# A change to a kernel

A Trainium2 kernel in raw Bass. Each change is traced through the code before it is run; then its result is given, and at the end why.

## The inputs

From the reference program:

~~~python
D_MODEL = 1024
BATCH = 1
SEQ = 512
DEPTH = 1
GRID_W = 64
CTX_LEN = 256
N_HEADS_NA = 8
HEAD_DIM_NA = 64
WIN_H = 8
WIN_W = 16
NA_QCOLS = 16
NA_KCOLS = 32
N_HEADS_MLA = 8
MLA_Q_RANK = 768
MLA_KV_RANK = 256
MLA_NOPE_DIM = 64
MLA_ROPE_DIM = 32
MLA_V_DIM = 64
D_FF = 2816
ROPE_BASE = 10000.0
RMS_EPS = 1e-6
ATTN_QBLOCK = 128
N_MOD = 9
HALF_STEP = 0.5
NA_WIDTH = N_HEADS_NA * HEAD_DIM_NA
MLA_QK_DIM = MLA_NOPE_DIM + MLA_ROPE_DIM
IN_SPLITS = (NA_WIDTH, 2 * NA_WIDTH, 3 * NA_WIDTH, 3 * NA_WIDTH + MLA_Q_RANK,
             3 * NA_WIDTH + MLA_Q_RANK + MLA_KV_RANK,
             3 * NA_WIDTH + MLA_Q_RANK + MLA_KV_RANK + MLA_ROPE_DIM)
IN_COLS = IN_SPLITS[-1] + 2 * D_MODEL
PLE_DIM = 256
ML_HEADS = 4
ML_DQK = 128
ML_DV = 256
ML_CONV = 4
ML_CHUNK = 64
SW_Q_HEADS = 16
SW_KV_HEADS = 4
SW_HEAD_DIM = 64
SW_WINDOW = 128
D_FF_2 = 4 * D_MODEL
EPS = 1e-6
ML_QK_W = ML_HEADS * ML_DQK
ML_V_W = ML_HEADS * ML_DV
SW_Q_W = SW_Q_HEADS * SW_HEAD_DIM
def setup_inputs(seed=0):
    out = dict(first_inputs(seed))
    for name, value in second_inputs(seed + 1).items():
        if name != "x":
            out[name + "_2"] = value
    return out
def setup_inputs(seed=0):
    import zlib
    import numpy as np
    out = dict(_drawn_inputs(seed))
    spreads = {}
    factors = {'norm_g': 4.601,
     'b_gate': 3.954,
     'g_q_lora': 8.0,
     'g_kv_lora': 8.0,
     'rpb': 8.0,
     'mlstm_norm_g_2': 4.099,
     'sinks_2': 36.306,
     'norm_ple_g_2': 35.088}
    for name, (base, spread) in spreads.items():
        noise = np.random.default_rng([zlib.crc32(name.encode()), seed]).standard_normal(out[name].shape)
        drawn = base * np.exp(spread * noise) if base else spread * noise
        out[name] = jnp.asarray(drawn.astype(out[name].dtype))
    for name, factor in factors.items():
        out[name] = (out[name] * factor).astype(out[name].dtype)
    return out
~~~

## The kernel

This version passes the check below. Parts that the changes do not touch are left out, as marked.

~~~python
from contextlib import ExitStack
import numpy as np
import concourse.bass as bass
from concourse import mybir
F32 = mybir.dt.float32
ALU = mybir.AluOpType
ACT = mybir.ActivationFunctionType
AX = mybir.AxisListType
P = 128
D = 1024
KC = D // P
S = 512
CTX = 256
T = S + CTX
# ... lines 15 to 17 left out
GRID_W, GRID_H = 64, 8
N_BLK, Q_COLS, K_COLS, WIN_W = 4, 16, 32, 16
K_START = [min(max(j * Q_COLS - WIN_W // 2, 0), GRID_W - K_COLS) for j in range(N_BLK)]
NA_HEADS, NA_D = 8, 64
ML_Q_RANK, ML_KV_RANK, NOPE, ROPE, V_D = 768, 256, 64, 32, 64
QK_D = NOPE + ROPE
QR, KVR = ML_Q_RANK // P, ML_KV_RANK // P
FF = 2816 // P
FF2 = 4 * D // P
RPB_H, RPB_W = 15, 31
BIAS_W = K_COLS + Q_COLS
X_HEADS, X_DK, X_DV = 4, 128, 256
SW_HEADS, SW_KV, SW_D, SW_W = 16, 4, 64, 128
RING = 4
UNIT = 16 * P
# ... lines 33 to 64 left out
HALF = S // 2
PHASE = 8
UP2 = [SEQ["up2a"] + f if f < 16 else SEQ["up2c"] + f - 16 for f in range(FF)]
# ... lines 68 to 93 stand in the diff
        out[name] = at
        at += n
    return out, at
PARAM, N_PARAM = _places([("b_ada", 2 * N_MOD * KC), ("norm_g", 2 * 6 * KC), ("b_gate", 2 * KC), ("g_q", QR),
# ... lines 98 to 103 left out
NA_S = (0, 1, 6)
SCALE1, SCALE2, SCALE3, GATE1, GATE2, GATE3 = range(6)
OG_IN = ((2,), (3, 4), (5,), (6, 7))
def build(nc, xT, cB, w_ada, params, consts, weights, rpb, pT, out):
    with ExitStack() as ctx:
        def sb(name, n):
            return ctx.enter_context(nc.sbuf_tensor(name, [P, n], F32))
        def sem(name):
            return ctx.enter_context(nc.semaphore(name))
        def view(t, at, a, b):
            return t[:, at:at + a * b].rearrange("p (a b) -> p a b", a=a)
        bank = ctx.enter_context(nc.psum_tensor("banks", [P, 8, 512], F32))
        x_t = sb("residual", KC * T)
        h_t = sb("normed", KC * T)
        big = sb("big", 20736)
        ring = sb("weight_ring", RING * UNIT)
        sq_t = sb("scratch_a", 2 * T)
        tmp_t = sb("scratch_b", 2 * T)
# ... lines 122 to 124 left out
        bias_t = sb("rpb_rows", NA_HEADS * GRID_H * BIAS_W)
# ... lines 126 to 130 left out
        bm_t = sb("bias_mask", 2 * 256)
        p_sb = sb("p_embed", 2 * S)
        X = view(x_t, 0, KC, T)
        H = view(h_t, 0, KC, T)
        SQ = view(sq_t, 0, 2, T)
        TMP = view(tmp_t, 0, 2, T)
# ... lines 137 to 147 left out
        def con(name, i, n, rows=P):
            return cst[0:rows, CONST[name] + i:CONST[name] + i + n]
        ident, ones = con("ident", 0, P), con("ones", 0, P)
        eps = par("eps")
        HID = view(big, 0, FF, T)
        QA = view(big, 0, 4, S)
        KA = view(big, 2048, 4, T)
        VA = view(big, 5120, 4, N_BLK * 256 + CTX)
        CQ = view(big, 10240, QR, S)
        CKV = view(big, 13312, KVR, T)
        KR = big[:, 14848:14848 + T]
        VN = view(big, 15616, 10, 512)
        KM = view(big, 2048, NA_HEADS, T)
        OM = view(big, 8192, 4, S)
        QM = view(big, 15616, NA_HEADS, S)
        VM = view(big, 10240, 6, 512)
# ... lines 164 to 172 stand in the diff
            return [bias_t[:, (5 * s + i) * HALF:(5 * s + i + 1) * HALF] for i in range(5)]
        QK = view(big, 0, 8, S)
        VX = view(big, 4096, 4, 1024)
        QS = view(big, 8192, 8, S)
        KS = view(big, 12288, SW_KV, S)
        VS = view(big, 14336, 4, 256)
        YA = view(big, 15360, 8, S)
# ... lines 180 to 184 left out
        unit_begun = sem("unit_begun")
        inputs_landed, rpb_landed, stored = sem("inputs_landed"), sem("rpb_landed"), sem("output_stored")
        N_LOADS = 4
        dve_c = sem("dve_chain")
        def stages(count, name, *signals):
            shared = {s: sem(f"{name}_{s}") for s in signals}
            return [dict(shared, base=i * KC, turn=i) for i in range(count)]
        def st(name, *signals):
            return stages(1, name, *signals)[0]
        ada = st("ada", "c_landed", "silu", "landed0", "landed1", "landed2", "landed3", "pair_landed0", "pair_landed1", "done", "got")
# ... lines 195 to 205 stand in the diff
        ana = st("att_na", "s", "bias", "biased", "max", "exp", "norm", "t", "tc", "pv", "oc")
        amla = st("att_mla", "s", "max", "exp", "norm", "t", "tc", "pv", "oc")
        asw = st("att_sw", "s", "biased", "max", "exp", "norm", "t", "tc", "pv", "oc")
# ... lines 209 to 214 left out
        gate = st("gates", "pre", "exp", "lf", "soft", "rows", "cols", "ready")
        ml = st("mlstm", "bcast", "minus_m", "diag", "e", "s", "w", "used", "acc", "floor", "num", "sq", "ssq", "root", "head")
        og = st("ogate", "done", "act", "gate", "free")
# ... lines 218 to 223 stand in the diff
            return rows.rearrange("p (r w) -> p r w", w=GRID_W)[:, :, first:first + K_COLS]
        def q_blocks(b):
            dst = QA[:, b, :].rearrange("p (j r c) -> p r j c", j=N_BLK, r=GRID_H)
# ... lines 227 to 232 left out
        def slot(n, at=0, k=UNIT):
            base = (n % RING) * UNIT + at
            return ring[:, base:base + k]
        def zones(v):
            return [bank[:, 3 * (v % 2) + i, 0:HALF] for i in range(3)]
# ... lines 238 to 241 left out
        def _(sp):
# ... lines 243 to 250 left out
            def load_pair(n, part, o, half, at, tiles):
# ... lines 252 to 254 left out
                dst = slot(n, 0, src.shape[0] * tiles * P).rearrange("p (u f) -> p u f", u=src.shape[0])
# ... lines 256 to 281 left out
        def _(pe):
            def begin(n, i=0):
                pe.wait_ge(landed[n % RING], i * 16 + 16 * (n // RING + 1))
            def mm(o, w, r, start, stop, first=False):
                ins = nc.tensor.matmul(o, w, r, start=start, stop=stop)
                if first:
                    ins.then_inc(unit_begun, 1)
                return ins
            def sum_squares(g, k, parts, banks, count=KC):
                pe.wait_ge(g["sq"], g["base"] + k + 1)
                for (a, b, _), n in zip(parts, banks):
                    last = nc.tensor.matmul(bank[:, n, 0:b - a], ones, SQ[:, k % 2, a:b],
                                            start=(k == 0), stop=(k == count - 1))
                return last
# ... lines 296 to 309 left out
            def out_chunks(g, free, n, i, o0, tiles, rhs, parts, per_unit, sums=None, peel=False):
                unit = -1
                for j in range(2):
                    if not (peel):
                        pe.wait_ge(free, o0 + (g["base"] + j - 1))
                    for t in range(tiles):
                        at = j * tiles + t
                        new = at // per_unit != unit
                        unit = at // per_unit
                        if new:
                            begin(n + unit, i)
                        for a, b, c in parts:
# ... lines 322 to 384 stand in the diff
                nc.tensor.matmul(bank[:, 6, :], ones, SQA[:, S:2 * S], start=False, stop=False)
                pe.wait_ge(g["done"], 4 * g["turn"] + 4)
                nc.tensor.matmul(bank[:, 6, :], ones, SQB[:, 0:S], start=False, stop=False)
                nc.tensor.matmul(bank[:, 6, :], ones, SQB[:, S:2 * S], start=False, stop=True).then_inc(g["used"], 1)
            def out_projection(g, free, name, tiles, rhs, parts, per_unit, sums):
                units = 2 * tiles // per_unit
                out_chunks(g, free, SEQ[name], 0, 0, tiles, rhs, parts, per_unit, sums, peel=True)
                if units == RING:
                    rounds(pe, 1, KC // 2, lambda i: out_chunks(g, free, SEQ[name], i, 2 * i, tiles, rhs, parts,
                                                                per_unit, sums))
                else:
# ... lines 396 to 402 stand in the diff
                    if o >= 2:
                        pe.wait_ge(g["free"], g["base"] + o - 1)
                    for q, rows in ((0, branch_a), (1, branch_b)):
# ... lines 406 to 577 left out
                      mla_values, 2, (4, 5), 2, 4)
            pe.wait_ge(amla["oc"], NA_HEADS)
            merged(mrg1, "merge1", 4, QA, OM)
# ... lines 581 to 592 stand in the diff
                n = SEQ["qk_m"] + b // 2
                if b % 2 == 0:
                    begin(n)
                if b >= 4:
                    pe.wait_ge(conv["mixed"], b - 3)
                for k in range(KC):
                    if b == 0:
                        pe.wait_ge(nmix["ready"], k + 1)
# ... lines 601 to 674 left out
            for h in range(X_HEADS):
# ... lines 676 to 701 left out
                for v in range(2):
                    pe.wait_ge(ml["sq"], 2 * h + v + 1)
# ... lines 704 to 706 left out
                    og_chunk(b)
            pe.wait_ge(ml["root"], X_HEADS)
            pe.wait_ge(og["act"], 8)
# ... lines 710 to 723 stand in the diff
                n = SEQ["ple"] + o
                s = o % 2
                begin(n)
                if o >= 2:
                    pe.wait_ge(ple["free"], o - 1)
                for k in range(KC):
                    if o == 0:
                        pe.wait_ge(nple["ready"], nple["base"] + k + 1)
# ... lines 732 to 740 left out
        def _(act):
# ... lines 742 to 754 left out
            def root(g, parts, banks, signal, features):
# ... lines 756 to 779 left out
            def down_out(g, o, j, parts, peeled):
# ... lines 781 to 786 left out
                for a, b, c in parts:
                    dst = H[:, o, a:b] if isinstance(o, int) else \
# ... lines 789 to 791 left out
            def down(g, parts):
# ... lines 793 to 797 left out
            def fast_snap(v):
                s1 = tmps(v % 2)[0]
                act.wait_ge(prod, 7 * v + 1)
# ... lines 801 to 821 stand in the diff
                    if m >= 1:
                        squares(v0, m - 1, rows, g)
                squares(v0, 3, rows, g)
            def squares(v0, m, rows, g):
                act.wait_ge(took, 5 * (v0 + m + 1))
# ... lines 827 to 872 left out
            def proj_out(b):
# ... lines 874 to 881 left out
                dst = KR[0:m, :] if b == 20 else (KA if b < 8 else CKV)[:, b % 4 if b < 12 else b - 18, :]
# ... lines 883 to 917 left out
            for h in range(NA_HEADS):
                act.wait_ge(gen["k"], h + 1)
                A(KM[0:NOPE, h, 0:S], bank[0:NOPE, 2 * (h % 2), :], ACT.Copy)
                A(KM[0:NOPE, h, S:T], bank[0:NOPE, 2 * (h % 2) + 1, 0:CTX], ACT.Copy).then_inc(gen["kc"], 1)
# ... lines 922 to 927 left out
            act.wait_ge(amla["pv"], NA_HEADS * 4)
            merge_gates(mrg1, True)
            act.wait_ge(mrg1["free"], KC)
# ... lines 931 to 945 stand in the diff
            norm(nmix, LAT, None)
            for b in range(8):
                act.wait_ge(conv["mixed"], b + 1)
                A(QK[:, b, :], TMP5[:, b % 2, :], ACT.Silu).then_inc(conv["ready"], 1)
            for b in range(0, 20, 2):
                act.wait_ge(prj2["done"], b + 1)
                if b < 8:
                    A(VX[:, 0:2, (b // 2) * 256:(b // 2 + 1) * 256],
                      bank[:, b % 4, :].rearrange("p (t n) -> p t n", t=2), ACT.Copy).then_inc(prj2["act"], 1)
# ... lines 955 to 1012 left out
                A(OG[b], OG[b], ACT.Sigmoid).then_inc(og["gate"], 1)
            act.wait_ge(ml["head"], X_HEADS)
            merge_gates(mrg2, False)
# ... lines 1016 to 1032 stand in the diff
                if o < KC:
                    act.wait_ge(ple["done"], o + 1)
                    if o >= 2:
                        act.wait_ge(nfin["xnew"], nfin["base"] + o - 1)
                    A(TMP5[:, o % 2, :], bank[:, 2 * (o % 2), :], ACT.Sigmoid).then_inc(ple["gate"], 1)
                if o >= 1:
                    k = o - 1
                    act.wait_ge(nfin["xnew"], nfin["base"] + k + 1)
                    if k >= 2:
                        act.wait_ge(nfin["sq_used"], nfin["base"] + k - 1)
# ... lines 1043 to 1045 left out
        def _(dve):
            V = nc.vector
            chain = [0]
# ... lines 1049 to 1052 left out
            def mark(ins):
                chain[0] += 1
                ins.then_inc(dve_c, 1)
                return chain[0]
            def norm(g, parts, scale, shifted):
                dve.wait_ge(g["root"], g["turn"] + len(parts))
                width = parts[-1][1]
# ... lines 1060 to 1064 left out
            def post_norm(g, parts, gate_row):
                dve.wait_ge(g["y_root"], len(parts))
                width = parts[-1][1]
# ... lines 1068 to 1100 left out
            def ada_add(m, n, acc):
                if isinstance(m, int):
                    dst, bias = mods_t[:, m:m + n], par("b_ada", m, n)
                else:
                    dst, bias = mods_t[:, bass.ds(m, n)], prm[:, bass.ds(m + PARAM["b_ada"], n)]
# ... lines 1106 to 1113 left out
            def product(g, f, j, parts):
                def hid(a, b):
                    return HID[:, f, a:b] if isinstance(f, int) else \
                        HID[:, bass.ds(f, 1), a:b].rearrange("p o t -> p (o t)")
                n = len(parts)
                dve.wait_ge(g["act"], n * f + 1)
                if n == 2:
                    V.tensor_tensor(hid(0, S), TMP[:, j, 0:S], bank[:, 3 * j + 1, :], ALU.mult)
                    dve.wait_ge(g["act"], n * f + 2)
                    V.tensor_tensor(hid(S, T), TMP[:, j, S:T], bank[:, 3 * j + 2, CTX:2 * CTX],
# ... lines 1124 to 1143 stand in the diff
                dve.wait_ge(dve_c, chain[0])
                dve.wait_ge(prod, 7 * v + 2)
                dve.wait_ge(snap, v + 1)
                V.tensor_tensor(u2, zb, s1, ALU.add).then_inc(took, 1)
                dve.wait_ge(prod, 7 * v + 4)
                V.tensor_tensor(u3, zb, s1, ALU.add).then_inc(took, 1)
                dve.wait_ge(took, 5 * v + 2)
                V.tensor_tensor(last22, zc, u3, ALU.add).then_inc(took, 1)
                dve.wait_ge(took, 5 * v + 3)
            def fast_c21(v, dst):
                dve.wait_ge(prod, 7 * v + 6)
                V.tensor_tensor(dst, zones(v)[1], tmps(v % 2)[0], ALU.add).then_inc(took, 1)
# ... lines 1156 to 1161 stand in the diff
                if f >= 2:
                    dve.wait_ge(hid, f - 1)
                fast_heads(v, x22)
                fast_c21(v, u3)
                dve.wait_ge(took, 5 * v + 4)
# ... lines 1167 to 1175 stand in the diff
                dve.wait_ge(took, 5 * v + 5)
# ... lines 1177 to 1182 stand in the diff
                fast_c12(v, Y2[:, o, :])
            def down_add(v, o, old1, old2, new1, new2):
                _, u2, u3, x22, _ = tmps(v % 2)
                fast_heads(v, x22)
                link(V.tensor_tensor(u2, u2, old2[:, o, :], ALU.add))
                mark(V.tensor_tensor(new2[:, o + 1, :], x22, old2[:, o + 1, :], ALU.add))
                dve.wait_ge(prod, 7 * v + 5)
                mark(V.tensor_tensor(new1[:, o, :], zones(v)[0], old1[:, o, :], ALU.add))
                fast_c21(v, u3)
                dve.wait_ge(took, 5 * v + 4)
                mark(V.tensor_tensor(new1[:, o + 1, :], u3, old1[:, o + 1, :], ALU.add))
                fast_c12(v, new2[:, o, :])
# ... lines 1195 to 1202 stand in the diff
                def body(i):
                    for j in range(2):
                        residual_add(g, done, 2 * i + j, j)
                rounds(dve, 0, KC // 2, body)
            def merge(g, dst):
                for o in range(KC):
                    s = o % 2
                    dve.wait_ge(g["gate"], 2 * (g["base"] + o) + 1)
                    mark(V.tensor_tensor(SQ5[:, s, :], SQ5[:, s, :], bank[:, 4 * s + 2, :], ALU.mult))
                    dve.wait_ge(g["gate"], 2 * (g["base"] + o) + 2)
# ... lines 1213 to 1255 left out
            dve.wait_ge(ada["got"], 1 + KC + 28)
            mark(gate_coef(GATE1, 2, 0.5, 1))
            mark(scale_coef(SCALE2, 4, 2))
# ... lines 1259 to 1264 stand in the diff
            for b in range(1, 21, 2):
                dve.wait_ge(proj["done"], b + 1)
                s = b % 3
                if b < 4:
                    dst, src = q_blocks(b)
                    V.tensor_scalar(dst, src, NA_D ** -0.5, None, ALU.mult).then_inc(proj["dve"], 1)
                elif 8 <= b < 12:
                    for dst, src in v_blocks(b):
                        ins = V.tensor_copy(dst, src)
                    ins.then_inc(proj["dve"], 1)
                elif 12 <= b < 18:
                    V.tensor_copy(CQ[:, b - 12, :], bank[:, 2 * s, :]).then_inc(proj["dve"], 1)
                else:
                    dst = (KA if b < 8 else CKV)[:, b % 4 if b < 12 else b - 18, :]
# ... lines 1279 to 1283 left out
            def na_maxima(u):
                dve.wait_ge(ana["bias"], u + 1)
                ins = V.tensor_tensor(bank[:, NA_S[u % 3], 0:256], bank[:, NA_S[u % 3], 0:256],
# ... lines 1287 to 1297 left out
            def na_take(h):
                e = NA_D * (h % 2)
                dst = QA[e:e + NA_D, h // 2, :].rearrange("p (r j c) -> p j r c", r=GRID_H, j=N_BLK)
# ... lines 1301 to 1333 left out
            def mla_maxima(u):
                s = u % 2
                V.tensor_reduce(stat_col(u, 0), bank[:, 2 * s:2 * s + 2, :].rearrange("p a b -> p (a b)")[:, 0:T],
                                AX.X, ALU.max, negate=True).then_inc(amla["max"], 1)
            def mla_take(h):
                e = V_D * (h % 2)
# ... lines 1340 to 1370 stand in the diff
            norm(nmix, LAT, plain("mix_g"), False)
            for b in range(8):
                dve.wait_ge(conv["raw"], b + 1)
                if b >= 2:
                    dve.wait_ge(conv["ready"], b - 1)
                acc = TMP5[:, b % 2, :]
                link(V.tensor_scalar(acc, bank[:, b % 4, :], par("conv", 4 * b + 3), None, ALU.mult))
                for back in range(1, 4):
                    ins = V.scalar_tensor_tensor(acc[:, back:S], bank[:, b % 4, 0:S - back],
# ... lines 1380 to 1383 left out
            for b in range(1, 20, 2):
# ... lines 1385 to 1391 left out
                elif b == 17:
                    for q in range(4):
                        ins = V.tensor_copy(KS[64 * (q // 2):64 * (q // 2) + 64, 2 + q % 2, :],
# ... lines 1395 to 1405 left out
            def sw_maxima(u):
                s, pair, lo = u % 2, u // 4, (P if u % 4 == 0 else 0)
                rows = bank[:, 2 * s:2 * s + 2, lo:256]
# ... lines 1409 to 1436 left out
            V.tensor_tensor(ROWS[0:4, 4, :], ROWS[0:4, 3, :], ROWS[0:4, 5, :], ALU.add).then_inc(gate["rows"], 1)
            dve.wait_ge(gate["cols"], 1)
            V.tensor_copy(ACOL, bank[:, 7, 0:16].rearrange("p (c h) -> p c h", c=4)).then_inc(gate["ready"], 1)
            for h in range(X_HEADS):
# ... lines 1441 to 1466 left out
                for v in range(2):
                    ins = V.scalar_tensor_tensor(YA[:, 2 * h + v, :], YA[:, 2 * h + v, :], par("mlstm_g", 2 * h + v),
# ... lines 1469 to 1471 left out
                ins.then_inc(ml["head"], 1)
            for b in range(8):
                dve.wait_ge(og["gate"], b + 1)
                if b == 0:
                    dve.wait_ge(ml["head"], X_HEADS)
                V.tensor_tensor(YA[:, b, :], YA[:, b, :], OG[b], ALU.mult).then_inc(og["free"], 1)
            merge(mrg2, MR2)
# ... lines 1479 to 1511 stand in the diff
            for o in range(KC):
                s = o % 2
                dve.wait_ge(ple["gate"], o + 1)
                V.tensor_tensor(TMP5[:, s, :], TMP5[:, s, :], bank[:, 2 * s + 1, :], ALU.mult).then_inc(ple["free"], 1)
                dve.wait_ge(ple["free"], o + 1)
                V.tensor_tensor(X[:, o, 0:S], X[:, o, 0:S], TMP5[:, s, :], ALU.add).then_inc(nfin["xnew"], 1)
            norm(nfin, LAT, plain("final_g"), False)
        @block.gpsimd
        def _(pool):
            for k in range(0, 2 * KC, 4):
                at = (k + KC) % (2 * KC)
# ... lines 1523 to 1537 left out
            for u in range(NA_HEADS * N_BLK):
# ... lines 1539 to 1541 left out
                at = K_START[j] - Q_COLS * j + Q_COLS
                nc.gpsimd.tensor_tensor(bm_t[:, 256 * (u % 2):256 * (u % 2) + 256].rearrange("p (a k) -> p a k", a=8),
                                        BIAS[:, h, :, at:at + K_COLS], con("na_mask", j * K_COLS, K_COLS).unsqueeze(1)
# ... lines 1545 to 1552 stand in the diff
                    pool.wait_ge(prod, 7 * (v - 1))
                T(w[2], a11, a21, ALU.subtract).then_inc(sums_c, 1)
                T(w[0], a21, a22, ALU.add)
                pool.wait_ge(sums_c, 2 * v + 1)
                T(w[1], a22, w[2], ALU.subtract).then_inc(sums_c, 1)
                pool.wait_ge(sums_c, 2 * v + 2)
                T(w[3], a12, w[1], ALU.subtract).then_inc(sums, 1)
# ... lines 1560 to 1572 left out
def _weights(i):
    out = np.zeros((N_UNITS, P, UNIT), np.float32)
    def put(name, units):
        units = units.reshape(units.shape[0], P, -1)
# ... lines 1577 to 1581 left out
    def down(w):
# ... lines 1583 to 1647 left out
        at = NOPE + axis * 2 * half
# ... lines 1649 to 1699 left out
~~~

## The check

Each version is built for the chip and then run in the instruction-level simulator with its race detector on. The run must end, and the outputs must be finite and agree with the reference within bounds. A version can fail by a data race, a semaphore race, a deadlock, NaN or inf, wrong values, a read of memory that it has not written, or a refusal by the build. The simulator fills memory that was never written with NaN and refuses most reads of bytes that still belong to an earlier tile. The race detector takes semaphore waits and drains, with what follows from them, as order. Queue order serves between TensorE's matmuls and transposes, except in the row-tile case below; on another engine it does not order a compute instruction's write after an earlier compute instruction's read, whatever the distance. It also counts as data races, when nothing orders them, two engines on one PSUM bank and 32-partition quadrant, reads included; two matmuls from different row tiles of one tiling mode into one bank and quadrant; and two Pool instructions in which different Q7 cores both read or both write the same 16 partitions, the cores being counted from each operand's start partition. A wait on an engine's compute instruction covers its earlier compute instructions. Most reads of SBUF or PSUM bytes last written under another tensor's name are refused, padding included.

## Change 1, to the kernel above

~~~diff
--- before.py
+++ after.py
@@ -68,26 +68,32 @@
 UP3 = [SEQ["up3a"] + j if j < 8 else SEQ["up3b"] + j - 8 if j < 12 else SEQ["up3c"] + j - 12 for j in range(16)]
 DOWN2 = [SEQ["down2a"], SEQ["down2b"], SEQ["down2c"]]
 DOWN3 = [SEQ["down3a"], SEQ["down3b"], SEQ["down3c"], SEQ["down3d"]]
-FFN2 = [("up", 0, 8), ("up", 8, 16), ("down", 0, 4), ("up", 16, 22), ("down", 1, 4), ("down", 2, 3)]
-FFN3 = [("up", 0, 4), ("up", 4, 8), ("down", 0, 4), ("up", 8, 12), ("down", 1, 4), ("up", 12, 16), ("down", 2, 4),
-        ("down", 3, 4)]
-V_FFN2, V_FFN3 = 0, FF + 12
-V_UP2 = [0, 8, 20]
-V_DOWN2 = [16, 26, 30]
-V_UP3 = [34, 38, 46, 54]
-V_DOWN3 = [42, 50, 58, 62]
-V_END = 66
+FAST = []
+def _fast(n, kp, copied):
+    FAST.append((n, kp, copied))
+    return len(FAST) - 1
+def _ups(units, a, b):
+    return {f: _fast(units[f], 4, True) for f in range(a, b)}
+def _downs(units, i, kp, copied):
+    return [_fast(units[i] + m, kp, copied) for m in range(4)]
+V_UP2 = _ups(UP2, 1, 16)
+V_DOWN2 = [_downs(DOWN2, 0, 4, True)]
+V_UP2.update(_ups(UP2, 16, FF))
+V_DOWN2 += [_downs(DOWN2, 1, 4, False), _downs(DOWN2, 2, 3, False)]
+V_FFN3 = len(FAST)
+V_UP3 = _ups(UP3, 1, 8)
+V_DOWN3 = [_downs(DOWN3, 0, 4, False)]
+V_UP3.update(_ups(UP3, 8, 12))
+V_DOWN3.append(_downs(DOWN3, 1, 4, False))
+V_UP3.update(_ups(UP3, 12, 16))
+V_DOWN3 += [_downs(DOWN3, 2, 4, False), _downs(DOWN3, 3, 4, False)]
+V_END = len(FAST)
+TOTALS_2 = [6 + 4 * n for n in (0, 4, 8, 11)]
+TOTALS_3 = [TOTALS_2[-1] + 6 + 4 * n for n in (0, 4, 8, 12, 16)]
 def unit_of(v):
-    for name, starts, units, per in (("UP2", V_UP2, UP2, 8), ("UP3", V_UP3, UP3, 4)):
-        for i, at in enumerate(starts):
-            if at <= v < at + per and per * i + v - at < len(units):
-                return units[per * i + v - at], 4
-    for starts, units in ((V_DOWN2, DOWN2), (V_DOWN3, DOWN3)):
-        for i, at in enumerate(starts):
-            if at <= v < at + 4:
-                return units[i] + v - at, 3 if (units is DOWN2 and i == 2) else 4
+    return FAST[v][0:2]
 def copied_upto(v):
-    return sum(1 for u in range(v + 1) if not any(at <= u < at + 4 for at in V_DOWN2[1:] + V_DOWN3))
+    return sum(1 for u in range(v + 1) if FAST[u][2])
 def _places(columns):
     at, out = 0, {}
     for name, n in columns:
@@ -164,9 +170,22 @@
         PM = view(big, 13312, 3, T)
         MR1 = view(big, 2048, KC, S)
         HR = [view(big, 0, PHASE, S), view(big, 4096, PHASE, S)]
-        HT = view(big, 8192, 4, 4 * HALF)
-        TH = view(big, 12288, 4, 4 * HALF)
+        HT = [view(big, 8192, 3, 4 * HALF), view(big, 11264, 2, 4 * HALF)]
+        TH = view(big, 13312, 3, 4 * HALF)
         SUMS = [big[:, 16384:18432], big[:, 18432:20480]]
+        def row_sum(buffer, rows, i, p, n=1):
+            if buffer < 2 and i == 0:
+                return rows[:, 2 * p:2 * (p + n):2, HALF:S]
+            if buffer == 2 and i == 0:
+                t, at = (bias_t, 10 * HALF) if p < 2 else (bm_t, 0)
+            elif buffer == 1 and i == 3:
+                t, at = (sq_t, 2 * S) if p < 2 else (tmp_t, 2 * S)
+            else:
+                t, at = None, 0
+            if t is not None:
+                return t[:, at + p % 2 * HALF:at + (p % 2 + n) * HALF].rearrange("p (k t) -> p k t", k=n)
+            block = (HT + [TH])[buffer][:, i - 1, :]
+            return block[:, p * HALF:(p + n) * HALF].rearrange("p (k t) -> p k t", k=n)
         Y1, Y2 = H[:, :, S:S + HALF], X[:, :, S:S + HALF]
         SQA, SQB = sq_t[:, 0:2 * S], tmp_t[:, 0:2 * S]
         def tmps(s):
@@ -195,11 +214,11 @@
         p_landed = sem("p_landed")
         up1 = st("up1", "done", "act", "free")
         down1, out1 = stages(2, "sublayer", "done", "free", "sq", "sq_used")
-        out2 = st("add", "done")
+        out2 = dict(st("add", "done"), base=KC)
         n0 = st("norm_0", "sq", "sq_used", "root", "scaled", "ready")
         na, nb = (st(f"norm_{n}", "y_root", "xnew", "sq", "sq_used", "root", "scaled", "ready") for n in ("a", "b"))
-        nmix = st("norm_mix", "y_root", "xnew", "sq", "sq_used", "root", "ready")
-        nmlp, nfin = stages(2, "norm_late", "xnew", "sq", "sq_used", "root", "ready")
+        nmix, nmlp, nfin = stages(3, "norm_late", "xnew", "sq", "sq_used", "root", "ready")
+        nmix["y_root"] = sem("norm_mix_y_root")
         nple = st("norm_ple", "root", "ready")
         proj = st("proj", "done", "act", "dve")
         vt = st("vt", "done", "act", "dve")
@@ -218,6 +237,7 @@
         sums, sums_c, prod = sem("weight_sums"), sem("weight_sums_chain"), sem("fast_products")
         snap, c11, took = sem("first_copied"), sem("c11_taken"), sem("products_taken")
         silued, hid, hts = sem("second_gate"), sem("hidden_done"), sem("row_sums")
+        first_done, first_act = sem("first_unit_done"), sem("first_unit_act")
         sq2, sq3 = stages(2, "squares", "done", "added", "used")
         block = ctx.enter_context(nc.Block())
         def grid_cols(rows, first):
@@ -322,63 +342,67 @@
                             last = mm(bank[:, 2 * j + c, 0:b - a], slot(n + unit, (at % per_unit) * P, P),
                                       rhs[:, t, a:b], t == 0, t == tiles - 1, new and c == 0)
                     last.then_inc(g["done"], 1)
-                    if sums and not (peel and j == 0):
+                    if sums and sums[0] is not g and not (peel and j == 0):
                         sg, banks = sums
                         pe.wait_ge(sg["sq"], o0 + (sg["base"] + j))
                         for (a, b, _), q in zip(parts, banks):
                             last = nc.tensor.matmul(bank[:, q, 0:b - a], ones, SQ[:, 1 - j, a:b],
                                                     start=(peel and j == 1), stop=False)
                         last.then_inc(sg["sq_used"], 1)
-            def fast(v, rows, t, rows_sem=None, rows_at=0, t_at=None):
+            def fast(v, rows, buffer, totals=None, freed=None):
                 n, kp = unit_of(v)
                 za, zb, zc = zones(v)
-                a = [slot(n, i * kp * P, kp * P) for i in range(4)]
                 w = [SUMS[v % 2][:, i * kp * P:(i + 1) * kp * P] for i in range(4)]
-                def product(z, stationary, moving, opens):
+                def raw(m, j):
+                    return lambda p: slot(n, (m * 2 * kp + 2 * p + j) * P, P)
+                def total(i):
+                    return lambda p: w[i][:, p * P:(p + 1) * P]
+                def rows_raw(j, l):
+                    return lambda p: rows[:, 2 * p + j, l * HALF:(l + 1) * HALF]
+                def rows_total(i):
+                    return lambda p: row_sum(buffer, rows, i, p)[:, 0, :]
+                def product(z, stationary, moving, opens, begins=False):
                     for p in range(kp):
-                        last = nc.tensor.matmul(z, stationary[:, p * P:(p + 1) * P], moving[:, p, :],
+                        last = nc.tensor.matmul(z, stationary(p), moving(p),
                                                 start=opens and p == 0, stop=p == kp - 1, skip_group_check=True)
+                        if begins and p == 0:
+                            last.then_inc(unit_begun, 1)
                     return last.then_inc(prod, 1)
-                def raw(j, l):
-                    return rows[:, j * kp:(j + 1) * kp, l * HALF:(l + 1) * HALF]
-                def total(i):
-                    return t[:, i, 0:kp * HALF].rearrange("p (k t) -> p k t", k=kp)
                 begin(n)
                 if v >= 2:
                     pe.wait_ge(c11, copied_upto(v - 2))
                     pe.wait_ge(took, 5 * (v - 1))
-                for p in range(kp):
-                    if rows_sem is not None:
-                        pe.wait_ge(rows_sem, rows_at + p)
-                    last = mm(za, a[0][:, p * P:(p + 1) * P], raw(0, 0)[:, p, :], p == 0, p == kp - 1, p == 0)
-                last.then_inc(prod, 1)
+                if freed is not None:
+                    pe.wait_ge(hid, freed)
+                product(za, raw(0, 0), rows_raw(0, 0), True, True)
                 pe.wait_ge(sums, v + 1)
-                if t_at is not None:
-                    pe.wait_ge(hts, t_at + 2)
-                product(zb, w[1], total(1), True)
-                product(zc, w[0], total(0), True)
-                if t_at is not None:
-                    pe.wait_ge(hts, t_at + 3)
+                if totals is not None:
+                    pe.wait_ge(hts, totals)
+                product(zb, total(1), rows_total(1), True)
+                product(zc, total(0), rows_total(0), True)
                 pe.wait_ge(took, 5 * v + 1)
-                product(zb, w[2], total(2), False)
+                product(zb, total(2), rows_total(2), False)
                 pe.wait_ge(snap, v + 1)
-                product(za, a[1], raw(1, 0), False)
-                if t_at is not None:
-                    pe.wait_ge(hts, t_at + 4)
+                product(za, raw(0, 1), rows_raw(1, 0), False)
                 pe.wait_ge(took, 5 * v + 2)
-                product(zb, a[3], total(3), False)
+                product(zb, raw(1, 1), rows_total(3), False)
                 pe.wait_ge(took, 5 * v + 3)
-                product(zc, w[3], raw(1, 1), False)
-            def fast_up(vs, normed=None, t_at=None):
+                product(zc, total(3), rows_raw(1, 1), False)
+            def first_up(n, s, g):
+                begin(n)
+                for k in range(KC):
+                    pe.wait_ge(g["ready"], g["base"] + k + 1)
+                    for w in range(2):
+                        last = mm(bank[:, 3 * s + w, :], slot(n, (w * KC + k) * P, P), H[:, k, 0:S], k == 0,
+                                  k == KC - 1, k == 0 and w == 0)
+                last.then_inc(first_done, 1)
+            def fast_up(vs, hidden=None, totals=None):
+                for i, v in enumerate(vs):
+                    fast(v, H, 2, totals if i == 0 else None, hidden if i == 1 else None)
+            def fast_down(vs, i, hidden, totals):
+                pe.wait_ge(hid, hidden)
                 for v in vs:
-                    if normed is not None and v == vs[0]:
-                        fast(v, H, TH, normed["ready"], normed["base"] + 1, t_at)
-                    else:
-                        fast(v, H, TH)
-            def fast_down(v0, i, t, hidden, t_at):
-                pe.wait_ge(hid, hidden)
-                for v in range(v0, v0 + 4):
-                    fast(v, HR[i % 2], t, t_at=t_at if v == v0 else None)
+                    fast(v, HR[i % 2], i % 2, totals)
             def squares_total(g):
                 pe.wait_ge(g["added"], 2 * g["turn"] + 2)
                 nc.tensor.matmul(bank[:, 6, :], ones, SQA[:, 0:S], start=True, stop=False)
@@ -396,7 +420,16 @@
                     for i in range(1, KC // 2):
                         out_chunks(g, free, SEQ[name] + units * i, 0, 2 * i, tiles, rhs, parts, per_unit, sums)
                 sg, banks = sums
-                sum_squares(sg, KC - 1, parts, banks).then_inc(sg["sq_used"], 1)
+                if sg is g:
+                    pe.wait_ge(sg["sq_used"], sg["base"] + KC - 1)
+                    for (a, b, _), q in zip(parts, banks):
+                        nc.tensor.matmul(bank[:, q, 0:b - a], ones, TMP[:, 0, a:b], start=True, stop=False)
+                    pe.wait_ge(sg["sq"], sg["base"] + KC)
+                    for (a, b, _), q in zip(parts, banks):
+                        last = nc.tensor.matmul(bank[:, q, 0:b - a], ones, SQ[:, 1, a:b], start=False, stop=True)
+                    last.then_inc(sg["sq_used"], 1)
+                else:
+                    sum_squares(sg, KC - 1, parts, banks).then_inc(sg["sq_used"], 1)
             def merged(g, name, per_branch, branch_a, branch_b, rows_ready=None):
                 for o in range(KC):
                     s = o % 2
@@ -581,12 +614,12 @@
             pe.wait_ge(mrg1["free"], KC)
             out_projection(out1, out1["free"], "out1", KC, MR1, LAT, 16, (out1, (4, 5)))
             norm_sums(nb, LAT)
-            fast_up(range(0, 8), nb, 0)
-            fast_up(range(8, 16))
-            fast_down(16, 0, HT, 8, 4)
-            fast_up(range(20, 26))
-            fast_down(26, 1, HT, 16, 8)
-            fast_down(30, 2, TH, 22, 12)
+            first_up(UP2[0], (V_UP2[1] + 1) % 2, nb)
+            fast_up([V_UP2[f] for f in range(1, 16)], 1, TOTALS_2[0])
+            fast_down(V_DOWN2[0], 0, 8, TOTALS_2[1])
+            fast_up([V_UP2[f] for f in range(16, FF)])
+            fast_down(V_DOWN2[1], 1, 16, TOTALS_2[2])
+            fast_down(V_DOWN2[2], 2, 22, TOTALS_2[3])
             squares_total(sq2)
             norm_sums(nmix, LAT)
             for b in range(8):
@@ -710,14 +743,14 @@
             merged(mrg2, "merge2", 8, YA, QS, og["free"])
             pe.wait_ge(mrg2["free"], 2 * KC)
             out_projection(out2, nmlp["xnew"], "out2", KC, MR2, LAT, 16, (nmlp, (6,)))
-            fast_up(range(34, 38), nmlp, 16)
-            fast_up(range(38, 42))
-            fast_down(42, 0, HT, 26, 20)
-            fast_up(range(46, 50))
-            fast_down(50, 1, HT, 30, 24)
-            fast_up(range(54, 58))
-            fast_down(58, 2, HT, 34, 28)
-            fast_down(62, 3, TH, 38, 32)
+            first_up(UP3[0], (V_UP3[1] + 1) % 2, nmlp)
+            fast_up([V_UP3[j] for j in range(1, 8)], FF + 1, TOTALS_3[0])
+            fast_down(V_DOWN3[0], 0, FF + 4, TOTALS_3[1])
+            fast_up([V_UP3[j] for j in range(8, 12)])
+            fast_down(V_DOWN3[1], 1, FF + 8, TOTALS_3[2])
+            fast_up([V_UP3[j] for j in range(12, 16)])
+            fast_down(V_DOWN3[2], 2, FF + 12, TOTALS_3[3])
+            fast_down(V_DOWN3[3], 3, FF + 16, TOTALS_3[4])
             squares_total(sq3)
             pe.wait_ge(p_landed, 16)
             for o in range(KC):
@@ -801,21 +834,31 @@
                 if v >= 2:
                     act.wait_ge(took, 5 * (v - 1))
                 A(s1, zones(v)[0], ACT.Copy).then_inc(snap, 1)
+            def first_up2(s):
+                act.wait_ge(first_done, 1)
+                A(bias_t[:, 5 * s * HALF:(5 * s + 2) * HALF], bank[:, 3 * s, :], ACT.Silu).then_inc(first_act, 1)
+            def first_up3(s):
+                act.wait_ge(first_done, 2)
+                for w in range(2):
+                    A(HR[0][:, w, :], bank[:, 3 * s + w, :], ACT.Relu).then_inc(first_act, 1)
             def up2_units(vs):
                 for v in vs:
                     u2, g1 = tmps(v % 2)[1], tmps(v % 2)[4]
+                    if v == V_UP2[1] + 1:
+                        act.wait_ge(hid, 1)
                     fast_snap(v)
                     act.wait_ge(prod, 7 * v + 5)
                     A(g1, zones(v)[0], ACT.Silu).then_inc(c11, 1)
                     act.wait_ge(took, 5 * (v + 1))
                     A(u2, u2, ACT.Silu).then_inc(silued, 1)
-            def up3_units(v0, i):
+            def up3_units(js, i):
                 if i >= 2:
-                    act.wait_ge(prod, 7 * (V_DOWN3[i - 2] + 4))
-                for j in range(4):
-                    fast_snap(v0 + j)
-                    act.wait_ge(prod, 7 * (v0 + j) + 5)
-                    A(HR[i % 2][:, 2 * j, 0:HALF], zones(v0 + j)[0], ACT.Copy).then_inc(c11, 1)
+                    act.wait_ge(prod, 7 * (V_DOWN3[i - 2][3] + 1))
+                for j in js:
+                    v = V_UP3[j]
+                    fast_snap(v)
+                    act.wait_ge(prod, 7 * v + 5)
+                    A(HR[i % 2][:, 2 * (j % 4), 0:HALF], zones(v)[0], ACT.Copy).then_inc(c11, 1)
             def last_down(v0, rows, g):
                 for m in range(4):
                     fast_snap(v0 + m)
@@ -931,15 +974,16 @@
             down(out1, LAT)
             post_norm(nb, out1, LAT)
             norm(nb, LAT, 6)
-            up2_units(range(0, 16))
-            for v in range(16, 20):
+            first_up2((V_UP2[1] + 1) % 2)
+            up2_units([V_UP2[f] for f in range(1, 16)])
+            for m, v in enumerate(V_DOWN2[0]):
                 fast_snap(v)
                 act.wait_ge(prod, 7 * v + 5)
-                A(Y1[:, 2 * (v - 16), :], zones(v)[0], ACT.Copy).then_inc(c11, 1)
-            up2_units(range(20, 26))
-            for v in range(26, 30):
+                A(Y1[:, 2 * m, :], zones(v)[0], ACT.Copy).then_inc(c11, 1)
+            up2_units([V_UP2[f] for f in range(16, FF)])
+            for v in V_DOWN2[1]:
                 fast_snap(v)
-            last_down(30, H, sq2)
+            last_down(V_DOWN2[2][0], H, sq2)
             act.wait_ge(sq2["used"], 1)
             root(nmix, LAT, (6,), nmix["y_root"], D)
             norm_squares(nmix, S, 1)
@@ -1016,17 +1060,18 @@
             act.wait_ge(mrg2["free"], 2 * KC)
             norm_squares(nmlp, S, 1)
             norm(nmlp, LAT, None)
-            up3_units(34, 0)
-            up3_units(38, 1)
-            for v in range(42, 46):
+            first_up3((V_UP3[1] + 1) % 2)
+            up3_units(range(1, 4), 0)
+            up3_units(range(4, 8), 1)
+            for v in V_DOWN3[0]:
                 fast_snap(v)
-            up3_units(46, 2)
-            for v in range(50, 54):
+            up3_units(range(8, 12), 2)
+            for v in V_DOWN3[1]:
                 fast_snap(v)
-            up3_units(54, 3)
-            for v in range(58, 62):
+            up3_units(range(12, 16), 3)
+            for v in V_DOWN3[2]:
                 fast_snap(v)
-            last_down(62, X, sq3)
+            last_down(V_DOWN3[3][0], X, sq3)
             act.wait_ge(sq3["used"], 2)
             root(nple, LAT, (6,), nple["root"], D)
             for o in range(KC + 1):
@@ -1124,20 +1169,31 @@
                                     ALU.mult).then_inc(g["free"], 1)
                 else:
                     V.tensor_tensor(hid(0, S), TMP[:, j, 0:S], bank[:, 3 * j + 1, :], ALU.mult).then_inc(g["free"], 1)
-            def row_sums(dst, rows, kp):
-                def raw(j, l):
-                    return rows[:, j * kp:(j + 1) * kp, l * HALF:(l + 1) * HALF]
+            row_sums_done = [0]
+            def row_sums_of(buffer, rows, groups):
+                def raw(j, l, p, n):
+                    return rows[:, 2 * p + j:2 * (p + n):2, l * HALF:(l + 1) * HALF]
+                def each(i, a, b):
+                    for p, n in groups(i):
+                        V.tensor_tensor(row_sum(buffer, rows, i, p, n), a(p, n), b(p, n),
+                                        ALU.subtract).then_inc(hts, 1)
+                        row_sums_done[0] += 1
+                    return row_sums_done[0]
                 def total(i):
-                    return dst[:, i, 0:kp * HALF].rearrange("p (k t) -> p k t", k=kp)
-                at = row_sums_done[0]
-                V.tensor_tensor(total(0), raw(0, 1), raw(0, 0), ALU.subtract).then_inc(hts, 1)
-                dve.wait_ge(hts, at + 1)
-                V.tensor_tensor(total(1), raw(1, 1), total(0), ALU.subtract).then_inc(hts, 1)
-                V.tensor_tensor(total(2), raw(1, 1), raw(0, 1), ALU.subtract).then_inc(hts, 1)
-                dve.wait_ge(hts, at + 2)
-                V.tensor_tensor(total(3), raw(1, 0), total(1), ALU.subtract).then_inc(hts, 1)
-                row_sums_done[0] += 4
-            row_sums_done = [0]
+                    return lambda p, n: row_sum(buffer, rows, i, p, n)
+                at = each(2, lambda p, n: raw(1, 1, p, n), lambda p, n: raw(0, 1, p, n))
+                if buffer < 2:
+                    dve.wait_ge(hts, at)
+                at = each(0, lambda p, n: raw(0, 1, p, n), lambda p, n: raw(0, 0, p, n))
+                dve.wait_ge(hts, at)
+                at = each(1, lambda p, n: raw(1, 1, p, n), total(0))
+                dve.wait_ge(hts, at)
+                each(3, lambda p, n: raw(1, 0, p, n), total(1))
+            def pair_sums(i, p):
+                dve.wait_ge(dve_c, chain[0])
+                row_sums_of(i % 2, HR[i % 2], lambda i: [(p, 1)])
+            def all_sums():
+                row_sums_of(2, H, lambda i: [(0, 4)] if i > 1 else [(0, 2), (2, 2)])
             def fast_heads(v, last22):
                 s1, u2, u3, _, _ = tmps(v % 2)
                 _, zb, zc = zones(v)
@@ -1156,6 +1212,21 @@
             def fast_c12(v, dst):
                 dve.wait_ge(prod, 7 * v + 7)
                 return V.tensor_tensor(dst, zones(v)[2], tmps(v % 2)[1], ALU.add).then_inc(took, 1)
+            def first_up2(s):
+                dst = HR[0][:, 0, :]
+                dve.wait_ge(first_act, 1)
+                V.tensor_tensor(dst, bias_t[:, 5 * s * HALF:(5 * s + 2) * HALF], bank[:, 3 * s + 1, :],
+                                ALU.mult).then_inc(hid, 1)
+            def first_up3(s):
+                for w in range(2):
+                    dst = HR[0][:, w, :]
+                    dve.wait_ge(first_act, 2 + w)
+                    ins = V.tensor_tensor(dst, dst, bank[:, 3 * s + w, :], ALU.mult)
+                    if w == 0:
+                        mark(ins)
+                ins.then_inc(hid, 1)
+                dve.wait_ge(hid, FF + 1)
+                pair_sums(0, 0)
             def up2_unit(v, f):
                 _, u2, u3, x22, g1 = tmps(v % 2)
                 dst = HR[f // PHASE % 2][:, f % PHASE, :]
@@ -1167,9 +1238,13 @@
                 dve.wait_ge(c11, copied_upto(v))
                 mark(V.tensor_tensor(dst[:, 0:HALF], u3, g1, ALU.mult))
                 fast_c12(v, u2)
-                dve.wait_ge(silued, f + 1)
+                dve.wait_ge(silued, f)
                 V.tensor_tensor(dst[:, HALF:S], x22, u2, ALU.mult).then_inc(hid, 1)
-            def up3_unit(v, hr, t):
+                if f % 2 == 1:
+                    dve.wait_ge(hid, f + 1)
+                    pair_sums(f // PHASE, f % PHASE // 2)
+            def up3_unit(v, j):
+                hr, t = HR[j // 4 % 2], 2 * (j % 4)
                 fast_heads(v, hr[:, t + 1, HALF:S])
                 fast_c21(v, hr[:, t + 1, 0:HALF])
                 fast_c12(v, hr[:, t, HALF:S])
@@ -1177,6 +1252,8 @@
                 dve.wait_ge(c11, copied_upto(v))
                 rows = hr[:, t:t + 2, :]
                 V.scalar_tensor_tensor(rows, rows, 0.0, rows, ALU.max, ALU.mult).then_inc(hid, 1)
+                dve.wait_ge(hid, FF + j + 1)
+                pair_sums(j // 4, j % 4)
             def down2_first(v, o):
                 fast_heads(v, Y2[:, o + 1, :])
                 fast_c21(v, Y1[:, o + 1, :])
@@ -1195,8 +1272,17 @@
             def add_squares(g, m):
                 dve.wait_ge(g["done"], 4 * g["turn"] + m + 1)
                 V.tensor_tensor(SQA, SQA, SQB, ALU.add).then_inc(g["added"], 1)
+            def squares_added(g, width):
+                at = g["base"]
+                dve.wait_ge(g["sq"], at + 1)
+                V.tensor_copy(TMP[:, 0, 0:width], SQ[:, 0, 0:width]).then_inc(g["sq_used"], 1)
+                for o in range(1, KC - 1):
+                    dve.wait_ge(g["sq"], at + o + 1)
+                    dve.wait_ge(g["sq_used"], at + o)
+                    V.tensor_tensor(TMP[:, 0, 0:width], TMP[:, 0, 0:width], SQ[:, o % 2, 0:width],
+                                    ALU.add).then_inc(g["sq_used"], 1)
             def residual_add(g, done, o, j):
-                dve.wait_ge(done, o + (g["base"] + 1))
+                dve.wait_ge(done, o + 1)
                 x = X[:, o, 0:S] if isinstance(o, int) else X[:, bass.ds(o, 1), 0:S].rearrange("p o t -> p (o t)")
                 V.tensor_tensor(x, x, bank[:, 2 * j, :], ALU.add).then_inc(g["xnew"], 1)
             def residual_adds(g, done):
@@ -1259,6 +1345,7 @@
             mark(gate_coef(GATE2, 5, 1.0, 3))
             mark(scale_coef(SCALE3, 7, 4))
             link(gate_coef(GATE3, 8, 0.5, 5))
+            squares_added(down1, T)
             dve.wait_ge(down1["free"], KC)
             post_norm(na, BOTH, GATE1)
             norm(na, BOTH, modulated(SCALE2), True)
@@ -1340,31 +1427,23 @@
                 return V.tensor_copy(OM[e:e + V_D, h // 2, :], bank[e:e + V_D, 6 + h % 2, :])
             attention(amla, NA_HEADS * 4, mla_maxima, plain_normalise(amla, PM, T), 4, mla_take)
             merge(mrg1, MR1)
+            squares_added(out1, S)
             dve.wait_ge(out1["free"], 2 * KC)
             post_norm(nb, LAT, GATE2)
             norm(nb, LAT, modulated(SCALE3), True)
             dve.wait_ge(nb["ready"], KC)
-            row_sums(TH, H, 4)
-            for f in range(8):
-                up2_unit(f, f)
-            dve.wait_ge(hid, 8)
-            row_sums(HT, HR[0], 4)
-            for f in range(8, 16):
-                up2_unit(f, f)
-            for m in range(4):
-                down2_first(16 + m, 2 * m)
-            dve.wait_ge(prod, 7 * 20)
-            dve.wait_ge(hid, 16)
-            row_sums(HT, HR[1], 4)
-            for f in range(16, 22):
-                up2_unit(f + 4, f)
-            dve.wait_ge(prod, 7 * 26)
-            dve.wait_ge(hid, 22)
-            row_sums(TH, HR[0], 3)
-            for m in range(4):
-                down_add(26 + m, 2 * m, Y1, Y2, Y1, Y2)
-            for m in range(4):
-                down_add(30 + m, 2 * m, Y1, Y2, H[:, :, 0:HALF], H[:, :, HALF:S])
+            all_sums()
+            first_up2((V_UP2[1] + 1) % 2)
+            for f in range(1, 16):
+                up2_unit(V_UP2[f], f)
+            for m, v in enumerate(V_DOWN2[0]):
+                down2_first(v, 2 * m)
+            for f in range(16, FF):
+                up2_unit(V_UP2[f], f)
+            for m, v in enumerate(V_DOWN2[1]):
+                down_add(v, 2 * m, Y1, Y2, Y1, Y2)
+            for m, v in enumerate(V_DOWN2[2]):
+                down_add(v, 2 * m, Y1, Y2, H[:, :, 0:HALF], H[:, :, HALF:S])
                 if m >= 2:
                     add_squares(sq2, m - 1)
             post_norm(nmix, LAT, GATE3)
@@ -1479,33 +1558,16 @@
             residual_adds(nmlp, out2["done"])
             norm(nmlp, LAT, plain("mlp_g"), False)
             XA, XB = X[:, :, 0:HALF], X[:, :, HALF:S]
-            dve.wait_ge(nmlp["ready"], KC)
-            row_sums(TH, H, 4)
-            for j in range(4):
-                up3_unit(34 + j, HR[0], 2 * j)
-            dve.wait_ge(hid, 26)
-            row_sums(HT, HR[0], 4)
-            for j in range(4):
-                up3_unit(38 + j, HR[1], 2 * j)
-            for m in range(4):
-                down_add(42 + m, 2 * m, XA, XB, XA, XB)
-            dve.wait_ge(hid, 30)
-            row_sums(HT, HR[1], 4)
-            for j in range(4):
-                up3_unit(46 + j, HR[0], 2 * j)
-            for m in range(4):
-                down_add(50 + m, 2 * m, XA, XB, XA, XB)
-            dve.wait_ge(hid, 34)
-            row_sums(HT, HR[0], 4)
-            for j in range(4):
-                up3_unit(54 + j, HR[1], 2 * j)
-            dve.wait_ge(prod, 7 * 58)
-            dve.wait_ge(hid, 38)
-            row_sums(TH, HR[1], 4)
-            for m in range(4):
-                down_add(58 + m, 2 * m, XA, XB, XA, XB)
-            for m in range(4):
-                down_add(62 + m, 2 * m, XA, XB, XA, XB)
+            all_sums()
+            first_up3((V_UP3[1] + 1) % 2)
+            for i in range(4):
+                for j in range(max(4 * i, 1), 4 * i + 4):
+                    up3_unit(V_UP3[j], j)
+                if i >= 1:
+                    for m, v in enumerate(V_DOWN3[i - 1]):
+                        down_add(v, 2 * m, XA, XB, XA, XB)
+            for m, v in enumerate(V_DOWN3[3]):
+                down_add(v, 2 * m, XA, XB, XA, XB)
                 if m >= 2:
                     add_squares(sq3, m - 1)
             norm(nple, LAT, plain("ple_g"), False)
@@ -1545,8 +1607,9 @@
                                         .to_broadcast([P, GRID_H, K_COLS]), ALU.add).then_inc(ana["bias"], 1)
             def weight_sums(v):
                 n, kp = unit_of(v)
-                a11, a12, a21, a22 = (slot(n, i * kp * P, kp * P) for i in range(4))
-                w = [SUMS[v % 2][:, i * kp * P:(i + 1) * kp * P] for i in range(4)]
+                a11, a12, a21, a22 = (slot(n, m * 2 * kp * P, 2 * kp * P).rearrange("p (k j c) -> p k j c", j=2, c=P)[:, :, j, :]
+                                      for m in range(2) for j in range(2))
+                w = [SUMS[v % 2][:, i * kp * P:(i + 1) * kp * P].rearrange("p (k c) -> p k c", c=P) for i in range(4)]
                 T = nc.gpsimd.tensor_tensor
                 pool.wait_ge(landed[n % RING], 16 * (n // RING + 1))
                 if v >= 2:
~~~

### Trace

1. The hunks in order:
   - Unit tables become the `FAST` list, with `V_UP2`, `V_DOWN2`, `V_UP3`, `V_DOWN3` and `TOTALS_*`.
   - `HT`/`TH` are re-cut in `big`. `row_sum` places totals in `HR`, `bias_t`, `bm_t`, `sq_t` and `tmp_t`.
   - `out2` gets base 8. `nmix`, `nmlp` and `nfin` share one set of semaphores. `first_done` and `first_act` are new.
   - PE: no square sums inside `out_chunks` when `sums[0] is g`. `fast` takes even/odd K tiles. `first_up` and a new tail of `out_projection` are added.
   - ACT: `first_up2`, `first_up3`, renumbered units.
   - DVE: `row_sums_of`, `pair_sums`, `all_sums`, `squares_added`, the first units, and the rewritten FFN2 and FFN3 sequences.
   - Pool: strided views for the weight sums.

2. Numbering. FFN2 has 15 ups (v 0..14), 4 downs (15..18), 6 ups (19..24) and 8 downs (25..32), so `V_FFN3` = 33. FFN3 has 7+4+4+4+4+8 = 31 units, so `V_END` = 64. The copied flag is true for ups and for the first down of FFN2, where ACT does increment `c11`. `copied_upto` therefore matches the increments.

3. Weight layout. The old reads were block i = 2m+j at `i*kp*P`, which puts K tile j*kp+k at position m*2kp + j*kp + k, natural K order within m. The new read is `(m * 2 * kp + 2 * p + j) * P`, K tile 2p+j. The rows are `rows[:, 2 * p + j, ...]`, the same tile. Pool's `"p (k j c) -> p k j c"` takes the same parity, and a11, a12, a21, a22 come out in the order (m,j) = 00, 01, 10, 11. Down2c with kp=3 reads HR tiles 0..5, features 16..21. The host layout needs no change.

4. Space for totals. Buffer 0 uses `big` 8192..11264, buffer 1 uses 11264..13312 and buffer 2 uses 13312..16384, meeting `SUMS` at 16384. `bias_t` has 8*8*48 = 3072 columns, and 10*256+512 = 3072 fits. `bm_t` has 512 and takes 512. `sq_t` and `tmp_t` have 1536 and are used at 1024..1536, beyond `SQA`/`SQB`. All operands are SBUF with at most three dims, and nothing runs out of range.

5. Does total 0 in `HR` destroy a value still wanted? It overwrites raw(0,1). PE reads raw (0,0), (1,0) and (1,1) only. Total 2, the only later use of raw(0,1), is computed first, and `if buffer < 2: dve.wait_ge(hts, at)` orders the overwrite after it. That closes it.

6. `hts` counts. `all_sums` increments 1 (i=2), 2 (i=0), 2 (i=1), 1 (i=3) = 6, and a pair gives 4. `TOTALS_2` = 6, 22, 38, 50, with 4, 8, 11 pairs. FFN3 starts at 56 = 50+6 and ends at 120. The pairs come from f=1,3,...,21, then 16 from j=0..15. Each PE wait can be met.

7. First units.
   - FFN2: `s` = (0+1)%2 = 1, banks 3 and 4. Unit v=0 has banks 0..2. Unit v=1 wants 3..5, and PE waits `hid` 1 at i==1. ACT also waits `hid` 1 before its snapshot into `tmps(1)`.
   - FFN3: `V_UP3[1]` = 33, s=0, banks 0 and 1. v=33 uses 3..5, and v=34 waits `hid` 23 = FF+1.
   - In `first_up3`, tile 0 is marked and tile 1 increments `hid`. The wait on `hid` 23 and `pair_sums`' wait on `dve_c` cover both before `pair_sums` reads.
   - `silued` now counts f, since f=0 has no ACT unit of that kind. Consistent.

8. `HR` reuse. For f=16, DVE has passed `down2_first` of v=18, which waits `prod` 7*18+7, after all reads of HR[0]. For j=8, `down_add` over `V_DOWN3[0]` stands before it, and ACT waits `7 * (V_DOWN3[0][3] + 1)`. Ordered.

9. Squares on DVE. `sq_used` gets 7 increments from DVE (o=0..6) and one from PE, total 8. The copy at o=0 is followed by `wait_ge(sq_used, at + o)` before each accumulate. PE waits base+7, reads `TMP[:, 0]`, then reads SQ[:,1] (o=7) after `sq` base+8. DVE's write of `TMP` follows `sq`, which follows the merges' `free`. Could DVE's earlier wait on `ada["got"]` block down1? That depends on lines left out, so nothing is concluded.

10. Shared norm semaphores. Bases are 0, 8, 16. `out2` base 8 makes PE wait `nmlp["xnew"]` ≥ 2i+8+j-1, which is chunk 2i+j-2 added. `residual_add` waits `done` ≥ o+1, since `out2["done"]` belongs to `out2` alone. Later readers use `g["base"]`, or `g["turn"]` for `root`; `nmix["y_root"]` is separate. Consistent.

11. Removed waits, FFN2. `dve.wait_ge(nb["ready"], KC)` stays in front of `all_sums()`, and `H` is complete there.

12. Removed waits, FFN3. The old lines were `dve.wait_ge(nmlp["ready"], KC)` then `row_sums(TH, H, 4)`. The new lines are `norm(nmlp, LAT, plain("mlp_g"), False)`, `XA, XB = ...`, `all_sums()`. Is there a wait inside instead? `all_sums` enters `row_sums_of(2, H, ...)`, whose first instruction is the total for i=2 with group (0,4). It reads H[:, 1:8:2, 256:512] and H[:, 0:8:2, 256:512], tiles 0 to 7. No wait precedes it, and buffer 2 skips even the wait after it. The i=0 groups then read H[:, 0:8:2, 0:512] in two parts, still without a wait. Only then comes `dve.wait_ge(hts, at)`.

13. Who writes those bytes? The `nmlp` norm produces `H` and signals `nmlp["ready"]`, which PE's `first_up` awaits per tile as base+k+1. The norm body is partly left out. Its printed wait is on `root`, before the H tiles are written, and this group has no `scaled` signal, which suggests that DVE itself writes H. If DVE writes, the read follows immediately on the same engine. The Trainium skill's VectorE page says the DRAIN does not make a same-engine read-after-write safe, with a measured stale tail and a semaphore as the remedy. If ACT writes some tiles, there is no order at all.

14. Could another wait cover it? `first_up3` waits `first_act`, which follows PE's `first_done` and all `ready` values, but it stands after `all_sums()`. The `dve_c` and `hid` waits come later too. Tile 7 is written last and is read at once by total 2. Elsewhere the code waits on every such dependence (`ple["free"]` o+1 before rereading TMP5). Nothing printed orders this one.

15. Weighing. Layout, counts, banks and space hold. The unresolved point is the left-out order around ada. The finding is the unordered read of `H` in the second `all_sums()`, present on every schedule unless a left-out tail of `norm` waits. The forecast is that the race detector reports the DVE read of `H` against the norm's write.

Verdict before the run: it fails with a data race (chance of passing: 24 in 100).

### Result

The version failed with a data race.

~~~text
RaceCondition: Single-core race (core 0)
READ(normed) without proper synchronization with prior op WRITE(normed) which is DVE instruction #1597, but this READ is only synchronized with DVE instructions through #1595.
Prior Instruction I-11645 : DVE TensorScalarPtr out=[dt.float32@normed_set+768:[[6144, 128], [1, 512]]] in=[dt.float32@residual_set+768:[[6144, 128], [1, 512]], dt.float32@params_sb_set+281:[[355, 128], [1, 1]], dt.float32@rstd_set:[[768, 128], [1, 512]]] op0=AluOpType.mult reverse0=False op1=AluOpType.mult reverse1=False apply_transpose=False is_tensor_scalar_addr=False is_scalar_tensor_tensor=True is_tensor_tensor_scan=False negate_second_output=False  update:S[norm_late_ready]++1
Current Instruction I-11652 : DVE TensorTensor out=[dt.float32@big_set+14336:[[20736, 128], [1, 1024]]] in=[dt.float32@normed_set+1024:[[6144, 128], [1536, 4], [1, 256]], dt.float32@normed_set+256:[[6144, 128], [1536, 4], [1, 256]]] op=AluOpType.subtract  update:S[row_sums]++1
~~~

## Trying a fix

Step 12 names it. The prior write puts H tile 1 at normed+768 and increments norm_late_ready; the read, out at big+14336, is total 2, from normed+256 and +1024. The DVE's order reaches #1595, not #1597. The removed nmlp["ready"] wait must return with base 8.

~~~diff
--- before.py
+++ after.py
@@ -1559,4 +1559,5 @@
             norm(nmlp, LAT, plain("mlp_g"), False)
             XA, XB = X[:, :, 0:HALF], X[:, :, HALF:S]
+            dve.wait_ge(nmlp["ready"], nmlp["base"] + KC)
             all_sums()
             first_up3((V_UP3[1] + 1) % 2)
~~~

The shared semaphore gets 8 increments from nmix and 8 from nmlp, so the wait for 16 covers all eight H tiles before any total reads them. PE already waits for the same final count, and the DVE norm that raises it stands before the added wait, so no new deadlock is expected. FFN2 keeps its own wait on nb["ready"]. The remaining risk is a second fault later in FFN3, where the new pair sums and first unit had not all run; the printed counts there agree. Chance of passing: 85 in 100.

The patched version passed the check.

The run confirms that waiting for 16 on the shared count orders all eight tiles before the row sums, and no second fault appeared; the patched version was not run on a chip. It cures the fault and gives up no part of the change: the first total reads tiles 0 to 7, so a smaller count would not do. Of the two `all_sums()` calls only this one lacked its wait, since the first FFN kept `dve.wait_ge(nb["ready"], KC)`.

## Why change 1 failed

The check decides the case: outside TensorE it takes waits and drains as order, so queue order on the DVE does not order a read after a write. Before the change, `dve.wait_ge(nmlp["ready"], KC)` stood between the norm and the row sums, with a base of 0. The repair's `nmlp["base"] + KC` is the same wait counted on the shared semaphore.

On a chip (not run), the named tile 1 pair is likely spared by the later tiles' writes between. Tile 7 is likely written just before the read; the Trainium skill's VectorE page measured a stale tail where the next op copies the tail of a tile just written, and one intervening op removes it, but here the read comes to tile 7 only after tiles 1, 3 and 5, so that measurement does not settle this pair.

The trace in hindsight. Steps 12 to 14 decided it: the removed wait, the first read, and no other wait before it. Step 13 inferred from the missing `scaled` signal that DVE writes `H`, since the norm body is left out. The message confirms this for tile 1, and there it rules out the ACT alternative. Step 14 points at tile 7, where the message names tile 1; both are read by the same instruction.

Step 5 is loose in "Total 2, the only later use of raw(0,1)": total 0 reads raw(0,1) too, in place, after total 2. The order that the step gives stands.

The `ada["got"]` doubt of step 9 rested on left-out lines, and the patched version shows no such deadlock. Step 9's "follows the merges' `free`" fits only `out1`, where ACT waits on `mrg1["free"]` before `down(out1, LAT)`; no merge precedes `down1`. The patched version also bears out the counts, banks and layout under this check.

To carry over. When a helper's call loses the wait before it, check whether any instruction ahead of the helper's own waits touches what earlier instructions, those of its own engine too, wrote or still read, and whether another wait orders them. When the semaphore has come to count an earlier group too, the restored wait must add the new base: here a count of 16 where the old line waited for 8.
